# A change to a kernel

A Trainium2 kernel in raw Bass. Each change is traced through the code before it is run; then its result is given, and at the end why.

## The inputs

From the reference program:

~~~python
D_MODEL = 1024
BATCH = 1
SEQ = 256
DEPTH = 2
N_MIXERS = 2
DIFF_HEAD_DIM = 64
DIFF_HEADS = D_MODEL // (2 * DIFF_HEAD_DIM)
MOBA_HEAD_DIM = 64
MOBA_HEADS = D_MODEL // MOBA_HEAD_DIM
MOBA_BLOCK = 256
MOBA_TOPK = 3
Q_BLOCK = 128
MOBA_Q_CHUNK = 16
D_FF = 2816
N_EXPERTS = 8
TOP_K_EXPERTS = 2
D_EXPERT = 3584
NORM_EPS = 1e-6
SUBLN_EPS = 1e-5
N_DIFF_LAYERS = (DEPTH + 1) // 2
N_MOBA_LAYERS = DEPTH // 2
kernel_name = 'hybrid_diffattn_moba_moe_trunk'
_drawn_inputs = setup_inputs
def setup_inputs(seed: int = 0) -> dict:
    key = jax.random.key(seed)
    ks = jax.random.split(key, 18)
    D = D_MODEL
    nrm = jax.random.normal
    return {
        'x': nrm(ks[0], (BATCH, SEQ, D), jnp.float32),
        'norm_mix': 1.0 + 0.02 * nrm(ks[1], (DEPTH, D), jnp.float32),
        'norm_ffn': 1.0 + 0.02 * nrm(ks[2], (DEPTH, D), jnp.float32),
        'diff_w_qkv': nrm(ks[3], (N_DIFF_LAYERS, D, 3 * D), jnp.float32) * D ** -0.5,
        'diff_w_o': nrm(ks[4], (N_DIFF_LAYERS, D, D), jnp.float32) * D ** -0.5,
        'diff_lambda': 0.1 * nrm(ks[5], (N_DIFF_LAYERS, 4, DIFF_HEAD_DIM), jnp.float32),
        'diff_subln': 1.0 + 0.02 * nrm(ks[6], (N_DIFF_LAYERS, 2 * DIFF_HEAD_DIM), jnp.float32),
        'moba_w_qkv': nrm(ks[7], (N_MOBA_LAYERS, D, 3 * D), jnp.float32) * D ** -0.5,
        'moba_w_o': nrm(ks[8], (N_MOBA_LAYERS, D, D), jnp.float32) * D ** -0.5,
        'ffn_w_gate': nrm(ks[9], (N_DIFF_LAYERS, D, D_FF), jnp.float32) * D ** -0.5,
        'ffn_w_up': nrm(ks[10], (N_DIFF_LAYERS, D, D_FF), jnp.float32) * D ** -0.5,
        'ffn_w_down': nrm(ks[11], (N_DIFF_LAYERS, D_FF, D), jnp.float32) * D_FF ** -0.5,
        'moe_router': nrm(ks[12], (N_MOBA_LAYERS, D, N_EXPERTS), jnp.float32) * D ** -0.5,
        'moe_w_gate': nrm(ks[13], (N_MOBA_LAYERS, N_EXPERTS, D, D_EXPERT), jnp.float32) * D ** -0.5,
        'moe_w_up': nrm(ks[14], (N_MOBA_LAYERS, N_EXPERTS, D, D_EXPERT), jnp.float32) * D ** -0.5,
        'moe_w_down': nrm(ks[15], (N_MOBA_LAYERS, N_EXPERTS, D_EXPERT, D), jnp.float32) * D_EXPERT ** -0.5,
        'final_norm': 1.0 + 0.02 * nrm(ks[16], (D,), jnp.float32),
    }
def setup_inputs(seed=0):
    import zlib
    import numpy as np
    out = dict(_drawn_inputs(seed))
    spreads = {}
    factors = {}
    for name, (base, spread) in spreads.items():
        noise = np.random.default_rng([zlib.crc32(name.encode()), seed]).standard_normal(out[name].shape)
        drawn = base * np.exp(spread * noise) if base else spread * noise
        out[name] = __import__('jax').numpy.asarray(drawn.astype(out[name].dtype))
    for name, factor in factors.items():
        out[name] = (out[name] * factor).astype(out[name].dtype)
    return out
~~~

## The kernel

This version passes the check below. Parts that the changes do not touch are left out, as marked.

~~~python
import math
from contextlib import ExitStack
import numpy as np
import concourse.bass as bass
from concourse import mybir
F32 = mybir.dt.float32
F32R = mybir.dt.float32r
I32 = mybir.dt.int32
U32 = mybir.dt.uint32
ALU = mybir.AluOpType
ACT = mybir.ActivationFunctionType
AX = mybir.AxisListType
P = 128
GROUP = 512
RING = 7
# ... lines 16 to 21 left out
def trunk(nc, x, norm_mix, norm_ffn, diff_w_qkv, diff_w_o, diff_lambda, diff_subln, moba_w_qkv, moba_w_o,
          ffn_w_gate, ffn_w_up, ffn_w_down, moe_router, moe_w_gate, moe_w_up, moe_w_down, final_norm, out):
    _, T, D = x.shape
    TB = T // P
    KD = D // P
    FF = ffn_w_gate.shape[2]
    E, DE = moe_w_gate.shape[1], moe_w_gate.shape[3]
    W = 512
    NF = -(-FF // W)
# ... lines 31 to 34 left out
    EPS, SUB_EPS, SUB = 1e-6, 1e-5, 1.0 - (0.8 - 0.6 * math.exp(0.0))
# ... lines 36 to 45 left out
    QKV = [("qk", 0), ("v", 0), ("qk", 1), ("qk", 2), ("v", 1), ("qk", 3)]
# ... lines 47 to 49 left out
    for layer, (wqkv, wo) in enumerate(((diff_w_qkv, diff_w_o), (moba_w_qkv, moba_w_o))):
# ... lines 51 to 69 left out
    NS = len(slots)
# ... lines 71 to 105 left out
    with ExitStack() as ctx:
        def sb(name, shape, dt=F32, stack=ctx):
            return stack.enter_context(nc.sbuf_tensor(name, shape, dt))
        def sem(name):
            return ctx.enter_context(nc.semaphore(name))
# ... lines 111 to 122 left out
        xhi = sb("xhi", [P, KD, T], F32R)
        xlo = sb("xlo", [P, KD, T], F32R)
        resT = sb("resT", [P, KD, T])
        rowbuf = sb("rowbuf", [P, TB, D])
        rt = sb("rt", [P, KD, E])
        ident = sb("ident", [P, P])
# ... lines 129 to 135 stand in the diff
        rstd = sb("rstd", [P, 2, TB])
        q_scale = sb("q_scale", [P, 2, PAIRS])
        halfneg = sb("halfneg", [P, 2 * PAIRS])
        second_head = sb("second_head", [P, 1])
        score_min = sb("score_min", [P, 2, UNITS, 2])
# ... lines 141 to 168 left out
        ihi = sb("ihi", [P, KD, P], F32R)
        ilo = sb("ilo", [P, KD, P], F32R)
# ... lines 171 to 177 left out
        rt_parts = sb("rt_parts", [P, KD, 2 * E], F32R)
# ... lines 179 to 209 left out
        extra_f = sb("extra_f", [P, 4])
        extra = sb("extra", [P, 4], I32)
        psA = ctx.enter_context(nc.psum_tensor("psA", [P, 2, W], F32))
        psB = ctx.enter_context(nc.psum_tensor("psB", [P, 2, W], F32))
        psY = ctx.enter_context(nc.psum_tensor("psY", [P, 4, W], F32))
# ... lines 215 to 223 stand in the diff
        slot_full = [sem(f"slot_full{r}") for r in range(RING)]
        hi_done = sem("hi_done")
        lo_done = sem("lo_done")
        group_used = sem("group_used")
        ident_set = sem("ident_set")
        consts = sem("consts")
        scales_set = sem("scales_set")
        gains_T = sem("gains_T")
        gains_set = sem("gains_set")
# ... lines 233 to 236 left out
        sq_done = sem("sq_done")
        sq_added = sem("sq_added")
        norm_mm = sem("norm_mm")
        norm_eps = sem("norm_eps")
        norm_set = sem("norm_set")
        norm_diag = sem("norm_diag")
# ... lines 243 to 248 stand in the diff
        qk_hi = sem("qk_hi")
        qk_done = sem("qk_done")
        v_done = sem("v_done")
        score_done = sem("score_done")
        min_done = sem("min_done")
# ... lines 254 to 261 left out
        resT_set = sem("resT_set")
# ... lines 263 to 323 left out
        def half_rows(t, half):
            return t[:, :, :].rearrange("p k t -> p (k t)").rearrange("p (b h n) -> p b h n", b=TB, n=W)[:, :, half, :]
        def row_parts(t, tb):
            return t[:, :, :].rearrange("p k t -> p (k t)")[:, tb * D:(tb + 1) * D]
        def place_of(c):
            return slice(c % 2 * P, c % 2 * P + P)
# ... lines 330 to 335 left out
        def blocks(t, first, n):
            return t[:, first:first + n, :].rearrange("p k t -> p (k t)")
        def T_part(which, first, n):
            return blocks(hid_parts(first // 4)[which], first % 4, n)
# ... lines 340 to 368 left out
        def out_row(tb):
            return blocks(resT, tb * KD // TB, KD // TB)
        def n_items(eng):
            eng.wait_ge(table_set, 1)
            return eng.value_load(extra[0:1, 0:1], min_val=0, max_val=3) + E
        def slot_landed(i, j):
            last = max(s for s in range(NS) if s % RING == (NS + j) % RING)
            return i * (16 * IS // RING) + full_at[last] + 16 * (j // RING + 1)
        def used_at(i, m):
            return i * IG + (NG + m)
        ATTN = [1, 4]
        TURNS = {0: 0, 1: 4, 4: 8}
        GAIN_ROW = (0, 2 * KD, KD, 3 * KD)
        NORM_OF = {0: 0, 2: 1, 3: 2}
        ADDED = {2: 0, 3: 4}
        PARTS = [(half, tb) for half in range(2) for tb in range(TB)]
        def turned(b, q):
            if b == 0:
                return psY[:, q, :]
            return psA[:, q, :] if q < 2 else psY[:, q - 2, :]
        def raw_block(b, q):
            return psY[:, q, :] if b == 0 else blocks(resT, 2 * q, 2)
        def four(ps):
            return ps[:, :, :].rearrange("p b (a t) -> p (b a) t", t=T)
        def half_of(t, half):
            return t[:, :, half * W:(half + 1) * W]
        def half_of_bank(half):
            return psY[:, 2 - 2 * half:4 - 2 * half, :]
        sq_first, sq_next = blocks(hidT, 0, 2), blocks(hidT, 2, 2)
        raw_sq = (sq_first, sq_next, rowbuf[:, 1, 0:W], rowbuf[:, 1, W:D])
        SUMMED = 4 * 3 + 2
        def slot_bank(q):
# ... lines 401 to 408 stand in the diff
                    sp.dma_start(rt[:, :, :], moe_router[0].rearrange("(k p) e -> p k e", p=P)).then_inc(router_in, 16)
                if s >= RING:
                    sp.wait_ge(group_used, first_group[s - RING + 1])
                dst = ring[s % RING][:, 0:groups * GROUP]
                if s in paired:
                    dst = dst.rearrange("p (k a n) -> p k a n", a=2, n=T)
                    first = 0
                    if s == 0:
                        for j in range(3):
# ... lines 418 to 423 stand in the diff
                else:
                    dst = dst.rearrange("p (k n) -> p k n", n=src.shape[2])
                    sp.dma_start(dst, src).then_inc(slot_full[s % RING], 16)
            used_past = sp.alloc_register("used_past")
            sp.reg_mov(used_past, NG + GS * (1 - RING))
            def load(r, dst, src):
                sp.wait_ge(group_used, used_past)
                sp.dma_start(dst, src).then_inc(slot_full[r], 16)
                sp.reg_add(used_past, used_past, GS)
            def item(i, e):
                for j, (kind, c) in enumerate(item_slots):
                    r = (NS + j) % RING
                    if kind == "down":
                        src = moe_w_down[0][e, c * W:(c + 1) * W, :].rearrange("(g p) n -> p g n", p=P)
                    else:
                        w = moe_w_gate if kind == "gate" else moe_w_up
                        src = w[0][e, :, c * W:(c + 1) * W].rearrange("(k p) n -> p k n", p=P)
                    load(r, ring[r][:, :].rearrange("p (k n) -> p k n", n=src.shape[2]), src)
                    if j == RING:
                        sp.wait_ge(y_out, i + 1)
                        sp.dma_start(out_rows_of[bass.ds(i * P, P), :], out_row(0)).then_inc(y_stored, 16)
            with sp.Fori(0, E) as i:
                item(i, i)
            n = n_items(sp)
            with sp.If(n > E):
                sp.wait_ge(table_set, 2)
                with sp.Fori(E, n) as i:
                    e = sp.value_load(extra[0:1, bass.ds(i - (E - 1), 1)], min_val=0, max_val=E - 1)
                    item(i, e)
            r = NS % RING
            load(r, ring[r][:, :].rearrange("p (k n) -> p k n", n=W), cols(moe_w_gate[0], KD, 0, W))
            for tb in range(TB):
                sp.wait_ge(out_first, tb + 1)
                sp.wait_ge(out_rows, tb + 1)
                sp.dma_start(out[0, tb * P:(tb + 1) * P, :], out_row(tb)).then_inc(stored, 16)
            sp.wait_ge(stored, 16 * TB)
        @block.scalar
        def _(act):
            split = [0]
            def split_to(n):
                n = min(-(-n // lo_piece(n)) * lo_piece(n), NG)
                while split[0] < n:
                    m, size = split[0], hi_piece(split[0])
                    s, g = group_of[m]
                    if s == 0 and g < 6:
                        act.wait_ge(head_in[g // 2], 32)
                    elif s == 0 or g == 0:
                        act.wait_ge(slot_full[s % RING], full_at[s])
                    if m >= HL:
                        act.wait_ge(group_used, m + size - HL)
                    nc.scalar.copy(hi_of(m, size), part_of(ring, s, g, size)).then_inc(hi_done, size)
                    split[0] += size
            def squares(b, q):
                if b:
                    act.wait_ge(res_done, ADDED[b] + q + 1)
                else:
                    act.wait_ge(resT_set, q + 1)
                if q >= 2 and b:
                    act.wait_ge(sq_added, 4 * NORM_OF[b] + q - 1)
                part = raw_sq[q if b == 0 else min(q, 1)]
                nc.scalar.activation(part, blocks(resT, 2 * q, 2), ACT.Square, scale=D ** -0.5).then_inc(sq_done, 1)
            def normed_hi(b, q):
                if b == 0:
                    act.wait_ge(turn_done, q + 1)
                else:
                    act.wait_ge(res_done, ADDED[b] + q + 1)
                for a in range(2):
# ... lines 491 to 496 stand in the diff
                    bank = turned(b, q)
                    act.wait_ge(turn_done, TURNS[b] + q + 1)
                    if b == 1:
                        ins = nc.scalar.activation(blocks(xhi, 2 * q, 2), bank, ACT.Copy,
                                                   scale=gain_cols[:, 4 * KD:4 * KD + 1])
                    else:
                        ins = nc.scalar.copy(blocks(xhi, 2 * q, 2), bank)
                    ins.then_inc(xhi_done, 1)
            def exps(layer, u):
                n = UNITS * layer + u
                keys = (u % TB + 1) * P
                for i in range(2):
                    act.wait_ge(min_done, 2 * n + i + 1)
                    ins = nc.scalar.activation(probs[:, u % 2, i, 0:keys], psY[:, i, 0:keys], ACT.Exp,
# ... lines 511 to 513 left out
            def copy_probT(layer, u):
                n = UNITS * layer + u
                blocks = (u % TB + 1) * (1 if layer == 0 else 2)
# ... lines 517 to 519 left out
                nc.scalar.copy(probsT[:, u % 2, 0:blocks, :], psY[:, 2, 0:blocks * P]).then_inc(probT_out, 1)
            def head_square(u):
# ... lines 522 to 526 left out
                nc.scalar.activation(junk[:, :], rowbuf[:, tb, pair * P:(pair + 1) * P], ACT.Square,
                                     accum_out=head_ssq[:, pair // 2, at:at + 1]).then_inc(o_ssq, 1)
            def split_qk(layer, j):
# ... lines 530 to 532 left out
                for a, (dst, src) in enumerate(((q_hi, q_raw), (k_hi, k_raw))):
                    act.wait_ge(qk_raw, n + a + 1)
                    nc.scalar.copy(dst[j % 2][:, :, :], src[j % 2][:, :, :]).then_inc(qk_hi, 1)
            def copy_values(layer, idx):
                half = QKV[idx][1]
                act.wait_ge(norm_set, 2 * layer + 1)
                act.wait_ge(group_used, first_group[first_slot["qkv", layer] + idx + 1])
                ps = psA if idx % 2 == 0 else psB
                for tb in range(TB):
                    ins = nc.scalar.activation(val[:, tb, half * W:(half + 1) * W], ps[:, tb, :], ACT.Copy,
# ... lines 543 to 550 stand in the diff
            for q in range(KD // 2):
                normed_hi(0, q)
                split_to(2 * q + 2)
# ... lines 554 to 559 stand in the diff
                    split_to(first_group[s0 + 1] + 4)
                for q in range(KD // 2):
                    squares(3 * layer, q)
                for j in range(2):
                    split_to(first_group[s0 + j + 1] + AHEAD)
# ... lines 565 to 568 left out
                for t in range(STEPS):
                    if layer == 0 and t >= 3:
                        head_square(t - 3)
                    if t < FIRST_WO:
                        exps(layer, t)
                        split_to(fill_middle(layer, t) + AHEAD)
# ... lines 575 to 578 left out
                        split_to(filled[layer][t + 1] + AHEAD)
                    else:
                        if layer == 0 and t == STEPS - 1:
                            head_square(UNITS - 1)
                        split_to(filled[layer][t + 1] + AHEAD)
# ... lines 584 to 598 left out
                split_to(end)
# ... lines 600 to 602 left out
                split_to(end - 2 + AHEAD)
                for q in range(2):
                    normed_hi(2, q)
                split_to(end + AHEAD)
                for q in range(2, 4):
                    normed_hi(2, q)
                split_to(end + AHEAD + 4)
                for q in range(KD // 2):
                    squares(2, q)
                for c in range(NF):
# ... lines 613 to 616 left out
                    last = down_slot[c - 1] if 0 < c < NF - 1 else up_slot[c]
# ... lines 618 to 621 left out
                    nc.scalar.copy(flat(hid_parts(c)[0], w), flat(hidT, w)).then_inc(hhi_done, 1)
# ... lines 623 to 630 left out
            nc.scalar.copy(rt_parts[:, :, 0:E], rt[:, :, :]).then_inc(rt_split, 1)
            nc.scalar.copy(ident_r[:, :], ident[:, :])
            nc.scalar.copy(count[:, 0, :], ones[:, :])
            nc.scalar.copy(count[:, 1, :], before[:, :]).then_inc(count_set, 1)
            def item_split(i, first, last):
                for m in range(first, last, 2):
# ... lines 637 to 640 left out
                    nc.scalar.copy(hi_of(NG + m, 2), item_part(ring, j, g, 2)).then_inc(hi_done, 2)
            def gather_hi(i, q):
                act.wait_ge(gather_mm, 2 * i + (q + 1))
                for a in range(4):
                    col = GAIN_ROW[3] + 4 * q + a
# ... lines 646 to 648 left out
            def hidden_hi(i, c):
                act.wait_ge(m_hidT, i * NE + (c + 1))
                nc.scalar.copy(hhi[:, :, place_of(c)], psB[:, 1, :].rearrange("p (b t) -> p b t", t=P)).then_inc(m_hhi, 1)
            def raw_hi(first, n):
                nc.scalar.copy(T_part(0, first, n), blocks(resT, first, n)).then_inc(thi_done, n)
            def raw_square(q):
                nc.scalar.activation(raw_sq[q], blocks(resT, 2 * q, 2), ACT.Square, scale=D ** -0.5).then_inc(sq_done, 1)
            def rows_out(half):
                act.wait_ge(rowT_mm, 2 * half + 2)
                nc.scalar.copy(half_of(rowbuf, half), half_of_bank(half)).then_inc(rows_set, 1)
            def rows_hi(half):
                act.wait_ge(rows_set, half + 1)
                for tb in range(TB):
                    nc.scalar.activation(half_rows(xhi, half)[:, tb, :], rowbuf[:, tb, half * W:(half + 1) * W],
                                         ACT.Copy, scale=rstd[:, 0, tb:tb + 1]).then_inc(rowhi_done, 1)
# ... lines 664 to 678 left out
            nc.scalar.copy(logitT[:, :], psA[0:2 * E, 0, 0:T]).then_inc(logitT_out, 1)
# ... lines 680 to 689 left out
            nc.scalar.copy(pos[:, :, :], psA[:, 0, 0:3 * E].rearrange("p (b e) -> p b e", e=E)).then_inc(pos_set, 1)
# ... lines 691 to 695 left out
            with act.Fori(0, n) as i:
# ... lines 697 to 703 left out
                for c in range(NE):
# ... lines 705 to 710 left out
                    nc.scalar.activation(hid, psA[:, 0, :], ACT.Silu).then_inc(m_silu, 1)
# ... lines 712 to 725 left out
            for part, (half, tb) in enumerate(PARTS):
                act.wait_ge(add_done, part + 1)
                cs = slice(half * W, (half + 1) * W)
                nc.scalar.activation(out_row(tb)[:, cs], rowbuf[:, tb, cs], ACT.Square, scale=D ** -0.5,
                                     accum_out=ssq[:, half, tb:tb + 1]).then_inc(ssq_done, 1)
            act.wait_ge(rstd_done, 1)
            for tb in range(TB):
                act.wait_ge(out_gained, tb + 1)
                part = out_row(tb)[:, 0:W]
                nc.scalar.activation(part, part, ACT.Copy, scale=rstd[:, 1, tb:tb + 1]).then_inc(out_first, 1)
        @block.gpsimd
        def _(pool):
# ... lines 738 to 746 left out
            link(nc.gpsimd.memset(ident[:, :], 0.0))
            select(ident[:, :], 1.0, ALU.not_equal, 0, [[-1, P]], 1).then_inc(ident_set, 1)
# ... lines 749 to 767 left out
            nc.gpsimd.tensor_tensor(q_scale[:, 1, :], q_scale[:, 1, :], repeat(second_head[:, 0], 1, PAIRS),
                                    ALU.mult).then_inc(scales_set, 1)
# ... lines 770 to 772 left out
            root(0, rstd_all[:, T:T + TB])
            for q in range(4):
                pool.wait_ge(o_ssq, (q + 1) * UNITS // 4)
                at = head_rstd[:, q, :]
                link(nc.gpsimd.tensor_scalar(at, head_ssq[:, q, :], 1.0 / P, SUB_EPS, ALU.mult, ALU.add))
                nc.gpsimd.tensor_tensor(at, at, halfneg[:, 0:2 * TB], ALU.pow).then_inc(o_rstd, 1)
            for norm in range(1, 3):
                root(norm, rstd_all[:, T:T + TB])
            pool.wait_ge(turn_done, 12)
            nc.gpsimd.memset(gate_of_slot[:, :], 0.0).then_inc(gate_set, 1)
            nc.gpsimd.memset(table[:, :, 0], float(T))
            nc.gpsimd.memset(table[:, :, 1], 0.0)
            nc.gpsimd.memset(minus_block[:, :], -float(P))
            nc.gpsimd.memset(minus_one[:, :], -1.0)
            nc.gpsimd.memset(euler[:, :], math.e)
            nc.gpsimd.iota(pairs[:, :, :, 0], pattern=[[0, 2], [P, TB]], base=0, channel_multiplier=1,
                           allow_small_or_imprecise_dtypes=True)
# ... lines 790 to 797 left out
            nc.gpsimd.tensor_scalar(first_place[:, :], expert_no[:, :], float(P), None, ALU.mult)
            nc.gpsimd.tensor_scalar(jump_base[:, :], expert_no[:, :], -float(P), float(P * (E - 1)), ALU.mult,
# ... lines 800 to 810 left out
            for tb in range(TB):
                pool.dma_start(x_rows[tb * P:(tb + 1) * P, :], f(row_parts(xhi, tb))).then_inc(scratch_set, 16)
# ... lines 813 to 815 left out
            link(tt(hit[:, :, :], hit[:, :, :], repeat(over[:, 5:5 + E], 1, 3), ALU.mult))
            link(tt(hit[:, :, :], hit[:, :, :], repeat(expert_no[:, :], 1, 3), ALU.mult))
# ... lines 818 to 821 left out
            link(nc.gpsimd.tensor_scalar(jump[:, :], over_before[:, :], float(P), None, ALU.mult))
            link(tt(jump[:, :], jump[:, :], jump_base[:, :], ALU.add))
            link(nc.gpsimd.tensor_scalar(far[:, :, :], pos[:, 0:TB, :], float(P), None, ALU.is_ge))
            link(tt(far[:, :, :], far[:, :, :], repeat(jump[:, :], 1, TB), ALU.mult))
            pool.wait_ge(pick_set, 2)
            link(tt(taken[:, :, :, :], chosen[:, :, :, :], repeat(far[:, :, :], 1, 2), ALU.mult))
# ... lines 828 to 833 left out
            link(tt(wtmp[:, 0, :], wtmp[:, 0, :], rstd[:, 0, :], ALU.mult))
# ... lines 835 to 837 left out
            tt(pairs[:, 1, :, 1], pairs[:, 0, :, 1], wtmp[:, 0, :], ALU.mult).then_inc(pairs_set, 1)
# ... lines 839 to 869 left out
            for a in range(2):
                if a:
                    pool.wait_ge(back_in, 16 * TB)
                for tb in range(TB):
                    nc.gpsimd.indirect_dma_start(rowbuf[:, tb, :], None, out_rows_of[:, :],
# ... lines 875 to 883 left out
        def _(dve):
# ... lines 885 to 890 left out
            def halve_to(n):
                n = min(-(-n // lo_piece(n)) * lo_piece(n), NG)
                while halved[0] < n:
                    m, size = halved[0], lo_piece(halved[0])
                    s, g = group_of[m]
                    dve.wait_ge(hi_done, m + size)
                    nc.vector.tensor_tensor(part_of(wlo, s, g, size), part_of(ring, s, g, size), f(hi_of(m, size)),
# ... lines 898 to 909 stand in the diff
                    bank = turned(b, q)
                    dve.wait_ge(xhi_done, 4 * b + q + 1)
                    hi, lo = f(blocks(xhi, 2 * q, 2)), blocks(xlo, 2 * q, 2)
                    if b == 1:
                        ins = nc.vector.scalar_tensor_tensor(out=lo, in0=bank, scalar=gain_cols[:, 4 * KD:4 * KD + 1],
                                                             in1=hi, op0=ALU.mult, op1=ALU.subtract)
                    else:
                        ins = nc.vector.tensor_tensor(lo, bank, hi, ALU.subtract)
                    ins.then_inc(xlo_done, 1)
            def add_block(bank, q, signal, n=1):
                r = blocks(resT, 2 * q, 2)
# ... lines 921 to 926 left out
            def sum_squares(norm):
                for q in range(1, KD // 2):
# ... lines 929 to 931 left out
            def norm_column(norm):
                dve.wait_ge(norm_mm, norm + 1)
                if norm < 3:
                    dst, src = rstd_all[:, T:T + TB], psY[:, 3, T:T + TB]
                else:
                    dst, src = rstd[:, 0, :], psB[:, 0, 0:TB * 64].rearrange("p (b n) -> p b n", n=64)[:, :, 0]
                nc.vector.tensor_scalar(dst, src, EPS, None, ALU.add).then_inc(norm_eps, 1)
            def norm_diagonals(norm):
                dve.wait_ge(norm_set, norm + 1)
                for tb in range(TB):
                    ins = nc.vector.tensor_scalar(hidT[:, 3, tb * P:(tb + 1) * P], ident[:, :],
                                                  rstd_all[:, T + tb:T + tb + 1], None, ALU.mult)
                ins.then_inc(norm_diag, 1)
            def norm_spread(norm):
                dve.wait_ge(spread_mm, norm + 1)
                link(nc.vector.tensor_copy(rstd_all[:, 0:T], psY[:, 3, 0:T]))
            def copy_qk(layer, idx):
                j = QKV[idx][1]
                dve.wait_ge(group_used, first_group[first_slot["qkv", layer] + idx + 1])
                if j >= 2:
                    dve.wait_ge(score_done, UNITS * layer + 4 * (j - 1))
                ps = psA if idx % 2 == 0 else psB
                for a in range(2):
                    pair = 2 * j + a
                    ins = nc.vector.scalar_tensor_tensor(
                        out=q_raw[j % 2][:, a, :], in0=ps[:, 0, a * T:(a + 1) * T],
                        scalar=q_scale[:, layer, pair:pair + 1], in1=rstd_all[:, 0:T], op0=ALU.mult, op1=ALU.mult)
                ins.then_inc(qk_raw, 1)
                nc.vector.tensor_tensor(k_raw[j % 2][:, :, :], ps[:, 1, :].rearrange("p (a t) -> p a t", t=T),
                                        repeat(rstd_all[:, 0:T], 1, 2), ALU.mult).then_inc(qk_raw, 1)
            def halve_qk(layer, idx):
                j = QKV[idx][1]
# ... lines 964 to 969 left out
            def minima(layer, u):
# ... lines 971 to 974 left out
                for i in range(2):
                    s = psY[:, i, 0:keys]
# ... lines 977 to 979 left out
            def combine(u):
# ... lines 981 to 983 left out
                link(nc.vector.tensor_scalar(mix[:, u:u + 1], prob_sum[:, 0, u, 0:1], prob_inv[:, 0, u, 1:2],
                                             small[:, 4:5], ALU.mult, ALU.mult))
                nc.vector.scalar_tensor_tensor(
                    out=probs[:, u % 2, 0, 0:keys], in0=probs[:, u % 2, 1, 0:keys], scalar=mix[:, u:u + 1],
                    in1=probs[:, u % 2, 0, 0:keys], op0=ALU.mult, op1=ALU.add).then_inc(mixed, 1)
# ... lines 989 to 991 left out
            def output_rows(layer, u):
                pair, tb = u // TB, u % TB
                dve.wait_ge(pv_done, UNITS * layer + u + 1)
                rows_ = rowbuf[:, tb, pair * P:(pair + 1) * P]
                if layer == 0:
                    nc.vector.tensor_scalar(rows_, psY[:, 3, 0:P], prob_inv[:, 0, u, 0:1], None,
                                            ALU.mult).then_inc(o_done, 1)
                else:
                    dve.wait_ge(mixed, UNITS + u + 1)
                    nc.vector.tensor_tensor(rows_.rearrange("p (i d) -> p i d", i=2),
                                            psY[:, 3, 0:P].rearrange("p (i d) -> p i d", i=2),
                                            repeat(prob_inv[:, 1, u, :], 2, 64), ALU.mult).then_inc(o_done, 1)
            def norm_heads(q):
                dve.wait_ge(o_rstd, q + 1)
                for tb in range(TB):
                    rows_ = rowbuf[:, tb, q * T:(q + 1) * T].rearrange("p (h d) -> p h d", d=P)
# ... lines 1008 to 1020 stand in the diff
                sum_squares(2 * layer)
                halve_to(filled[layer][0])
                norm_column(2 * layer)
                if layer == 0:
                    dve.wait_ge(lam_in, 16)
                    for i in range(2):
                        ins = nc.vector.tensor_tensor_reduce(
                            out=lam_prod, in0=lam[:, 2 * i, :], in1=lam[:, 2 * i + 1, :], scale=1.0, scalar=0.0,
                            op0=ALU.mult, op1=ALU.add, accum_out=small[:, i:i + 1])
# ... lines 1030 to 1033 left out
                    nc.vector.tensor_tensor(rt[:, :, :], rt[:, :, :], repeat(gain_cols[:, 3 * KD:4 * KD], 2, E),
                                            ALU.mult).then_inc(rt_gained, 1)
                norm_diagonals(2 * layer)
                halve_to(filled[layer][0] + 4)
# ... lines 1038 to 1040 left out
                halve_to(filled[layer][0] + LO_AHEAD)
# ... lines 1042 to 1046 left out
                for t in range(STEPS):
# ... lines 1048 to 1059 left out
                    if t < STEPS - 1:
                        halve_to(fill_middle(layer, t) + LO_AHEAD)
# ... lines 1062 to 1065 left out
                    halve_to(filled[layer][t + 1] + LO_AHEAD)
# ... lines 1067 to 1100 left out
                for c in range(NF):
# ... lines 1102 to 1110 left out
                    nc.vector.tensor_tensor(here, gate_ps, factor, ALU.mult).then_inc(gate_done, 1)
# ... lines 1112 to 1114 left out
                    nc.vector.tensor_tensor(up_ps, up_ps, factor, ALU.mult).then_inc(up_done, 1)
                    dve.wait_ge(up_done, c + 1)
                    nc.vector.tensor_tensor(here, up_ps, here, ALU.mult).then_inc(hid_done, 1)
                    last = down_slot[c - 1] if 0 < c < NF - 1 else up_slot[c]
# ... lines 1119 to 1137 left out
            def raw_lo(first, n):
                dve.wait_ge(thi_done, first + n)
# ... lines 1140 to 1161 left out
            for a in range(2):
                r = resT[:, 6 + a, :]
                nc.vector.tensor_tensor(r, psB[:, 1, a * T:(a + 1) * T], r, ALU.add).then_inc(block_added, 1)
# ... lines 1165 to 1206 left out
            def gather_lo(i, q):
                dve.wait_ge(ihi_done, 2 * i + (q + 1))
                for a in range(4):
                    k, col = 4 * q + a, GAIN_ROW[3] + 4 * q + a
                    nc.vector.scalar_tensor_tensor(
                        out=ilo[:, k, :], in0=slot_bank(q)[:, a * P:(a + 1) * P], scalar=gain_cols[:, col:col + 1],
                        in1=f(ihi[:, k, :]), op0=ALU.mult, op1=ALU.subtract).then_inc(ilo_done, 1)
# ... lines 1214 to 1223 left out
            with dve.Fori(0, n) as i:
# ... lines 1225 to 1227 left out
                for c in range(NE):
# ... lines 1229 to 1237 left out
                    nc.vector.tensor_tensor(hid, psB[:, 0, :], hid, ALU.mult).then_inc(m_hid, 1)
# ... lines 1239 to 1244 left out
            for half in range(2):
                ws = slice(half * W, (half + 1) * W)
                dve.wait_ge(yhi_done, half + 1)
                nc.vector.scalar_tensor_tensor(out=ylo[:, ws], in0=psY[:, half, :], scalar=gate_of_slot[:, 0:1],
                                               in1=f(yhi[:, ws]), op0=ALU.mult, op1=ALU.subtract).then_inc(ylo_done, 1)
# ... lines 1250 to 1256 left out
            for tb in range(TB):
                dve.wait_ge(ssq_done, tb + 1)
                nc.vector.tensor_tensor(out_row(tb)[:, 0:W], rowbuf[:, tb, 0:W], gain[:, 0:W], ALU.mult).then_inc(out_gained, 1)
            dve.wait_ge(rstd_done, 1)
            for tb in range(TB):
                nc.vector.scalar_tensor_tensor(out=out_row(tb)[:, W:D], in0=rowbuf[:, tb, W:D], scalar=rstd[:, 1, tb:tb + 1],
                                               in1=gain[:, W:D], op0=ALU.mult, op1=ALU.mult).then_inc(out_rows, 1)
        @block.tensor
        def _(pe):
# ... lines 1266 to 1270 left out
            def turn_heads(b, first, last):
                for q in range(first, last):
# ... lines 1273 to 1280 left out
                    for k in range(2):
                        for tb in range(TB):
                            chunk = slice((2 * q + k) * P, (2 * q + k + 1) * P)
                            ins = nc.tensor.transpose(turned(b, q)[:, k * T + tb * P:k * T + (tb + 1) * P],
                                                      rowbuf[:, tb, chunk], ident[:, :])
                    ins.then_inc(turn_done, 1)
            def sum_norm(norm):
                pe.wait_ge(sq_added, 4 * norm + 4)
                if norm == 0:
                    pe.wait_ge(xlo_done, 4)
                total = hidT[:, 2, :]
                for tb in range(TB):
                    ins = mm(psY[:, 3, T + tb:T + tb + 1], total[:, tb * P:(tb + 1) * P], ones[:, 0:1], start=True, stop=True)
                ins.then_inc(norm_mm, 1)
            def spread_norm(norm):
                pe.wait_ge(norm_diag, norm + 1)
                mm(psY[:, 3, 0:T], ones[:, :], hidT[:, 3, :], start=True, stop=True).then_inc(spread_mm, 1)
            def cols_group(s, g, b, ps):
                n = first_group[s] + g
                pe.wait_ge(lo_done, n + 1)
                pe.wait_ge(xlo_done, 4 * b + g // 2 + 1)
                for tb in range(TB):
                    xs = slice(tb * P, (tb + 1) * P)
                    ins = three(ps[:, tb, :], xhi[:, g, xs], xlo[:, g, xs], whi_of(n), wlo_of(n),
                                g == 0, g == KD - 1)
                ins.then_inc(group_used, 1)
            def turned_group(s, g, b, ps, w=W):
                n, per = first_group[s] + g, GROUP // w
# ... lines 1309 to 1315 stand in the diff
                                    k == 0 and fb % 2 == 0, k == KD - 1, shared=True)
                ins.then_inc(group_used, 1)
            def qkv_group(layer, idx, g):
                kind, j = QKV[idx]
                if g == 0 and idx >= 2:
                    last, at = QKV[idx - 2]
                    if last == "v":
                        pe.wait_ge(v_done, 2 * layer + at + 1)
# ... lines 1324 to 1330 stand in the diff
                    sum_norm(2 * layer)
                if idx == 1 and g == (4 if layer else 5):
                    spread_norm(2 * layer)
            def rows_block(n, fb, ps, xh, xl, start, stop):
                ws = slice(fb * P, (fb + 1) * P)
                return three(ps, whi_of(n)[:, ws], wlo_of(n)[:, ws], xh, xl, start, stop, shared=True)
            def block_of(half, fb):
                return (psA, psB)[half][:, fb // 2, fb % 2 * T:(fb % 2 + 1) * T]
            def rows_group(s, g, left, out, first, last):
# ... lines 1340 to 1343 left out
                for fb in range(4):
                    ins = rows_block(n, fb, out(half, fb), xh, xl, first and k == 0 and fb % 2 == 0,
                                     last and k == k_blocks - 1)
                ins.then_inc(group_used, 1)
            def wo_group(layer, j, g):
                def attn_left(k):
                    if j == 0 and g == 0:
                        pe.wait_ge(xlo_done, 4 * ATTN[layer] + 2)
                    elif j == 1:
                        pe.wait_ge(xlo_done, 4 * ATTN[layer] + 2 + k // 2 + 1)
                    return xhi[:, 4 * j + k, :], xlo[:, 4 * j + k, :]
                rows_group(first_slot["wo", layer] + j, g, attn_left, block_of, j == 0, j == 1)
            def fill(layer, first, last):
                for n in range(first, last):
                    s, g = group_of[n]
                    if s < first_slot["wo", layer]:
                        qkv_group(layer, s - first_slot["qkv", layer], g)
                    else:
                        wo_group(layer, s - first_slot["wo", layer], g)
            def scores(layer, u):
# ... lines 1364 to 1368 left out
                for part, (q, k) in enumerate(((q_hi, k_hi), (q_hi, k_lo), (q_lo, k_hi))):
                    for i in range(2):
                        rows_ = slice(64 * i, 64 * i + 64)
                        ins = mm(psY[:, i, 0:keys], q[w][rows_, a, tb * P:(tb + 1) * P], k[w][rows_, a, 0:keys],
                                 start=part == 0, stop=part == 2)
                ins.then_inc(score_done, 1)
            def turn_probs(layer, u):
# ... lines 1376 to 1383 left out
                for i in range(1 if layer == 0 else 2):
                    for kb in range(tb + 1):
                        ins = nc.tensor.transpose(psY[:, 2, at * P:(at + 1) * P],
                                                  probs[:, u % 2, i, kb * P:(kb + 1) * P], ident[:, :])
                        at += 1
                ins.then_inc(probT_done, 1)
            def weigh_values(layer, u):
# ... lines 1391 to 1397 left out
                for i in range(heads):
                    for kb in range(tb + 1):
                        c = pair * P + i * wide
                        ins = mm(psY[:, 3, i * wide:(i + 1) * wide], probsT[:, u % 2, i * (tb + 1) + kb, :],
                                 val[:, kb, c:c + wide], start=kb == 0, stop=kb == tb)
                ins.then_inc(pv_done, 1)
            def keep_clock(n, bank=None):
# ... lines 1405 to 1427 stand in the diff
                        fill(layer, start, middle)
                        start = middle
                    if t < FIRST_WO:
                        scores(layer, t)
# ... lines 1432 to 1455 left out
                for c in range(NF + 1):
                    if c < NF:
                        if c:
                            pe.wait_ge(gate_done, c)
                        for g in range(slots[gate_slot[c]][1]):
                            turned_group(gate_slot[c], g, 2, psA, width[c])
                        if c:
                            pe.wait_ge(hid_done, c)
                        for g in range(slots[up_slot[c]][1]):
                            turned_group(up_slot[c], g, 2, psB, width[c])
# ... lines 1466 to 1469 left out
                    if c:
                        pe.wait_ge(hlo_done, c)
                        for g in range(slots[down_slot[c - 1]][1]):
                            rows_group(down_slot[c - 1], g, lambda k, c=c: [part[:, k, :] for part in hid_parts(c - 1)],
                                       lambda half, fb: psY[:, 2 * half + fb // 2, fb % 2 * T:(fb % 2 + 1) * T],
# ... lines 1475 to 1477 left out
            pe.wait_ge(xlo_done, 4 * ATTN[1] + 4)
# ... lines 1479 to 1507 left out
            logits(4, KD).then_inc(logit_mm, 1)
# ... lines 1509 to 1528 left out
            mm(psA[:, 0, 2 * E:3 * E], count[:, 0, :], member[:, 1, :], start=False, stop=True).then_inc(pos_mm, 1)
# ... lines 1530 to 1554 left out
            def item_slot_products(i, j):
# ... lines 1556 to 1562 left out
                for g in range(GS):
# ... lines 1564 to 1573 left out
                    if j == 0:
                        pe.wait_ge(ilo_done, KD * i + (g + 1))
# ... lines 1576 to 1598 left out
            pe.wait_ge(ilo_done, KD * n + KD // 2)
# ... lines 1600 to 1621 left out
~~~

## The check

Each version is built for the chip and then run in the instruction-level simulator with its race detector on. The run must end, and the outputs must be finite and agree with the reference within bounds. A version can fail by a data race, a semaphore race, a deadlock, NaN or inf, wrong values, a read of memory that it has not written, or a refusal by the build. The simulator fills memory that was never written with NaN and refuses most reads of bytes that still belong to an earlier tile. The race detector takes semaphore waits and drains, with what follows from them, as order. Queue order serves between TensorE's matmuls and transposes, except in the row-tile case below; on another engine it does not order a compute instruction's write after an earlier compute instruction's read, whatever the distance. It also counts as data races, when nothing orders them, two engines on one PSUM bank and 32-partition quadrant, reads included; two matmuls from different row tiles of one tiling mode into one bank and quadrant; and two Pool instructions in which different Q7 cores both read or both write the same 16 partitions, the cores being counted from each operand's start partition. A wait on an engine's compute instruction covers its earlier compute instructions. Most reads of SBUF or PSUM bytes last written under another tensor's name are refused, padding included.

## Change 1, to the kernel above

~~~diff
--- before.py
+++ after.py
@@ -129,7 +129,7 @@
         ones = sb("ones", [P, P])
         before = sb("before", [P, P])
         slotno = sb("slotno", [P, P])
-        gain_rows = sb("gain_rows", [40, P])
+        gain_rows = sb("gain_rows", [64, P])
         gain_cols = sb("gain_cols", [P, 40])
         small = sb("small", [P, 16])
         ssq = sb("ssq", [P, 2, TB])
@@ -215,9 +215,10 @@
         x_rows = nc.dram_tensor("x_rows", [T + 1, D], F32, kind="Internal").ap()
         out_rows_of = nc.dram_tensor("out_rows_of", [(MAX_ITEMS + 1) * P, D], F32, kind="Internal").ap()
         table_of = nc.dram_tensor("table_of", [(MAX_ITEMS + 2) * P, 2], F32, kind="Internal").ap()
-        x_in = [sem(f"x_in{tb}") for tb in range(TB)]
+        x_in = [sem(f"x_in{half}") for half in range(2)]
         head_in = [sem(f"head_in{j}") for j in range(3)]
         gains_in = sem("gains_in")
+        more_gains_in = sem("more_gains_in")
         lam_in = sem("lam_in")
         gain_in = sem("gain_in")
         router_in = sem("router_in")
@@ -243,6 +244,8 @@
         spread_mm = sem("spread_mm")
         heads_done = sem("heads_done")
         turn_done = sem("turn_done")
+        first_hi = sem("first_hi")
+        first_lo = sem("first_lo")
         xhi_done = sem("xhi_done")
         xlo_done = sem("xlo_done")
         qk_raw = sem("qk_raw")
@@ -401,8 +404,11 @@
             return psY[:, 2 + q, :]
         @block.sync
         def _(sp):
-            for tb in range(TB):
-                sp.dma_start(rowbuf[:, tb, :], x[0, tb * P:(tb + 1) * P, :]).then_inc(x_in[tb], 16)
+            def x_half(half):
+                cs = slice(half * W, (half + 1) * W)
+                for tb in range(TB):
+                    sp.dma_start(rowbuf[:, tb, cs], x[0, tb * P:(tb + 1) * P, cs]).then_inc(x_in[half], 16)
+            x_half(0)
             for s, (src, groups) in enumerate(slots):
                 if s == 2:
                     sp.dma_start(lam, diff_lambda[0].partition_broadcast(P)).then_inc(lam_in, 16)
@@ -418,6 +424,8 @@
                             ks = slice(2 * j, 2 * j + 2)
                             for a in range(2):
                                 sp.dma_start(dst[:, ks, a, :], src[:, ks, a, :]).then_inc(head_in[j], 16)
+                            if j == 0:
+                                x_half(1)
                         first = 6
                     for a in range(2):
                         sp.dma_start(dst[:, first:, a, :], src[:, first:, a, :]).then_inc(slot_full[s % RING], 16)
@@ -491,6 +499,9 @@
                     col = GAIN_ROW[NORM_OF[b]] + 2 * q + a
                     ins = nc.scalar.activation(xhi[:, 2 * q + a, :], raw_block(b, q)[:, a * T:(a + 1) * T], ACT.Copy,
                                                scale=gain_cols[:, col:col + 1])
+                    if b == 0 and a == 0:
+                        ins.then_inc(first_hi, 1)
+                        split_to(2 * q + 1)
                 ins.then_inc(xhi_done, 1)
             def heads_hi(b, first, last):
                 for q in range(first, last):
@@ -543,8 +554,8 @@
                                                scale=rstd_all[:, T + tb:T + tb + 1])
                 ins.then_inc(v_done, 1)
             act.dma_start(gain_rows[0:2 * KD, :], norm_mix.rearrange("l (k p) -> (l k) p", p=P)).then_inc(gains_in, 16)
-            act.dma_start(gain_rows[2 * KD:4 * KD, :], norm_ffn.rearrange("l (k p) -> (l k) p", p=P)).then_inc(gains_in, 16)
-            act.dma_start(gain_rows[4 * KD:4 * KD + 1, :], diff_subln[:, :]).then_inc(gains_in, 16)
+            act.dma_start(gain_rows[4 * KD:6 * KD, :], norm_ffn.rearrange("l (k p) -> (l k) p", p=P)).then_inc(more_gains_in, 16)
+            act.dma_start(gain_rows[6 * KD:6 * KD + 1, :], diff_subln[:, :]).then_inc(more_gains_in, 16)
             act.wait_ge(ident_set, 1)
             nc.scalar.copy(small[:, 8:9], ident[:, 0:1])
             act.wait_ge(gains_set, 1)
@@ -554,6 +565,7 @@
             for q in range(KD // 2):
                 act.wait_ge(xlo_done, q + 1)
                 nc.scalar.copy(blocks(resT, 2 * q, 2), psY[:, q, :]).then_inc(resT_set, 1)
+            act.wait_ge(gains_set, 2)
             for layer in range(2):
                 s0 = first_slot["qkv", layer]
                 if layer == 0:
@@ -898,12 +910,18 @@
                                             ALU.subtract).then_inc(lo_done, size)
                     halved[0] += size
             def normed_lo(b, q):
-                dve.wait_ge(xhi_done, 4 * b + q + 1)
                 for a in range(2):
+                    if b == 0 and a == 0:
+                        dve.wait_ge(first_hi, q + 1)
+                    else:
+                        dve.wait_ge(xhi_done, 4 * b + q + 1)
                     k, col = 2 * q + a, GAIN_ROW[NORM_OF[b]] + 2 * q + a
                     ins = nc.vector.scalar_tensor_tensor(
                         out=xlo[:, k, :], in0=raw_block(b, q)[:, a * T:(a + 1) * T], scalar=gain_cols[:, col:col + 1],
                         in1=f(xhi[:, k, :]), op0=ALU.mult, op1=ALU.subtract)
+                    if b == 0 and a == 0:
+                        ins.then_inc(first_lo, 1)
+                        halve_to(2 * q + 1)
                 ins.then_inc(xlo_done, 1)
             def heads_lo(b, first, last):
                 for q in range(first, last):
@@ -1008,13 +1026,16 @@
                     ins = nc.vector.tensor_tensor(rows_, rows_, repeat(head_rstd[:, q, 2 * tb:2 * tb + 2], 2, P), ALU.mult)
                 ins.then_inc(heads_done, 1)
             dve.wait_ge(gains_T, 1)
-            nc.vector.tensor_copy(gain_cols[:, 0:4 * KD], psA[:, 0, 0:4 * KD])
-            nc.vector.tensor_scalar(gain_cols[:, 4 * KD:4 * KD + 1], psA[:, 0, 4 * KD:4 * KD + 1], SUB, None,
-                                    ALU.mult).then_inc(gains_set, 1)
+            nc.vector.tensor_copy(gain_cols[:, 0:2 * KD], psA[:, 0, 0:2 * KD]).then_inc(gains_set, 1)
             dve.wait_ge(gains_set, 1)
             for q in range(KD // 2):
                 normed_lo(0, q)
                 halve_to(2 * q + 2)
+            dve.wait_ge(gains_T, 2)
+            nc.vector.tensor_copy(gain_cols[:, 2 * KD:4 * KD], psB[:, 0, 0:2 * KD])
+            nc.vector.tensor_scalar(gain_cols[:, 4 * KD:4 * KD + 1], psB[:, 0, 2 * KD:2 * KD + 1], SUB, None,
+                                    ALU.mult).then_inc(gains_set, 1)
+            dve.wait_ge(gains_set, 2)
             for layer in range(2):
                 s0 = first_slot["qkv", layer]
                 halve_to(first_group[s0 + 1] + (0 if layer else 4))
@@ -1309,7 +1330,10 @@
                 pe.wait_ge(lo_done, n + 1)
                 for kk in range(per):
                     k = per * g + kk
-                    pe.wait_ge(xlo_done, 4 * b + k // 2 + 1)
+                    if b == 0 and k % 2 == 0:
+                        pe.wait_ge(first_lo, k // 2 + 1)
+                    else:
+                        pe.wait_ge(xlo_done, 4 * b + k // 2 + 1)
                     for fb in range(w // P):
                         ws = slice(kk * w + fb * P, kk * w + (fb + 1) * P)
                         ins = three(ps[:, fb // 2, (fb % 2) * T:(fb % 2 + 1) * T], whi_of(n)[:, ws], wlo_of(n)[:, ws], xhi[:, k, :], xlo[:, k, :],
@@ -1324,7 +1348,7 @@
                     else:
                         pe.wait_ge(qk_raw, 2 * (4 * layer + at) + 2)
                 elif g == 0 and layer == 0:
-                    pe.wait_ge(gains_set, 1)
+                    pe.wait_ge(gains_set, idx + 1)
                 (cols_group if kind == "v" else turned_group)(first_slot["qkv", layer] + idx, g, 3 * layer,
                                                               psA if idx % 2 == 0 else psB)
                 if idx == 1 and g == (1 if layer else 2):
@@ -1405,23 +1429,31 @@
                 for _ in range(n):
                     nc.tensor.transpose((psB[:, 1, :] if bank is None else bank)[:, 0:P], ident[:, :], ident[:, :])
             pe.wait_ge(ident_set, 1)
-            keep_clock(22)
-            pe.wait_ge(gains_in, 16 * 3)
-            nc.tensor.transpose(psA[:, 0, 0:4 * KD + 1], gain_rows[0:4 * KD + 1, :],
-                                ident[0:4 * KD + 1, 0:4 * KD + 1]).then_inc(gains_T, 1)
+            keep_clock(8)
+            pe.wait_ge(gains_in, 16)
+            nc.tensor.transpose(psA[:, 0, 0:2 * KD], gain_rows[0:2 * KD, :], ident[0:2 * KD, 0:2 * KD]).then_inc(gains_T, 1)
+            def turn_x(half):
+                pe.wait_ge(x_in[half], 16 * TB)
+                for k in range(4 * half, 4 * half + 4):
+                    for tb in range(TB):
+                        ins = nc.tensor.transpose(psY[:, k // 2, k % 2 * T + tb * P:k % 2 * T + (tb + 1) * P],
+                                                  rowbuf[:, tb, k * P:(k + 1) * P], ident[:, :])
+                    if k % 2:
+                        ins.then_inc(turn_done, 1)
+            turn_x(0)
+            pe.wait_ge(more_gains_in, 16 * 2)
+            nc.tensor.transpose(psB[:, 0, 0:2 * KD + 1], gain_rows[4 * KD:6 * KD + 1, :],
+                                ident[4 * KD:6 * KD + 1, 4 * KD:6 * KD + 1]).then_inc(gains_T, 1)
+            keep_clock(6)
+            for g in range(2):
+                qkv_group(0, 0, g)
+            turn_x(1)
             pe.wait_ge(consts, 1)
-            for tb in range(TB):
-                pe.wait_ge(x_in[tb], 16)
-                for k in range(KD):
-                    ins = nc.tensor.transpose(psY[:, k // 2, k % 2 * T + tb * P:k % 2 * T + (tb + 1) * P],
-                                              rowbuf[:, tb, k * P:(k + 1) * P], ident[:, :])
-                    if tb == TB - 1 and k % 2:
-                        ins.then_inc(turn_done, 1)
-            keep_clock(10)
             for layer in range(2):
                 for j in range(2):
                     for g in range(GS):
-                        qkv_group(layer, j, g)
+                        if layer or j or g >= 2:
+                            qkv_group(layer, j, g)
                 for t in range(STEPS):
                     start, middle, stop = filled[layer][t], fill_middle(layer, t), filled[layer][t + 1]
                     if t == 0:
~~~

### Trace

**Step 1. The hunks.**
- `gain_rows` grows to [64, P].
- `x_in` becomes per column half; new semaphores `more_gains_in`, `first_hi`, `first_lo`.
- SP: `x_half(0)` first, `x_half(1)` after the j=0 head loads; two DMAs of 16 per semaphore.
- ACT `normed_hi`: for b=0, a=0 it increments `first_hi` and calls `split_to(2q+1)`.
- ACT gain DMAs: `norm_ffn` to rows 32:48, `diff_subln` to row 48, both on `more_gains_in`.
- ACT: `wait_ge(gains_set, 2)` after the `resT` copies.
- DVE `normed_lo`: for b=0, a=0 it waits on `first_hi`, increments `first_lo`, calls `halve_to(2q+1)`.
- DVE: gain copy split; second part reads `psB[:, 0, 0:17]`.
- PE `turned_group`: even k of b=0 waits on `first_lo`.
- PE `qkv_group`: waits `gains_set >= idx+1`.
- PE prologue: two gain transposes (psA bank 0, psB bank 0), `turn_x(half)`, groups 0 and 1 moved before `turn_x(1)`, `consts` wait moved later.

**Step 2. Constants.** T=256, TB=2, KD=8, W=512, D=1024. `psY` is [P, 4, 512] fp32; 512 fp32 are 2048 bytes, so `psY[:, q, :]` is exactly one bank on all 128 partitions. `raw_block(0, q)` is `psY[:, q, :]`; a=0 is columns 0:256, a=1 is columns 256:512 of that same bank.

**Step 3. The x loads.** `x_in[half]` receives two DMAs, 32 in all; `turn_x` waits `16 * TB` = 32, the full count. `turn_x(0)` reads `rowbuf` columns 0:512 (k=0..3), `turn_x(1)` columns 512:1024 (k=4..7). Each matches its half. `turn_done` rises after k=1, 3, 5, 7 with both tb done, to 1, 2, 3, 4, as `normed_hi(0, q)` expects with `q + 1`. PE writes banks 2 and 3 in `turn_x(1)` while ACT and DVE may read banks 0 and 1: different banks. The write of bank 1 (k=2, 3) can overlap the reads of bank 0 only. Closed by `act.wait_ge(turn_done, q + 1)`.

**Step 4. The gains.** `gains_in` now has one DMA and is waited at 16; `more_gains_in` has two and is waited at 32. The first transpose reads rows 0:16, all written. The second reads rows 32:49, written by the two DMAs, with `ident[32:49, 32:49]`, an identity block starting at partition 32; the Trainium skill, "TensorE: Matmul & The Clock Gate", allows start partitions 0/32/64/96. Rows 16:32 and 49:64 are never read in the printed lines. DVE maps psB columns 0:16 to `gain_cols` 16:32 and column 16 to 32, the old layout. `GAIN_ROW[0]` = 0, so b=0 uses columns 0..7, covered by `gains_set` = 1.

**Step 5. Row tiles.** Does the second transpose share a bank with another row tile? It is a small tile at row 32 into psB bank 0. Its neighbours are `turn_x(0)` (psY banks 0, 1) and `keep_clock(6)` (psB bank 1, full 128 rows); the first gain transpose, at row 0, goes to psA bank 0. No bank is shared. Later matmul writes of psB bank 0 (idx=1) wait on `gains_set >= 2`, which follows `gains_T >= 2`.

**Step 6. ACT and DVE for q=0.**
ACT in order:
- A1 `activation(xhi[:, 0, :], psY[:, 0, 0:256])`, `first_hi` → 1.
- A2 `split_to(1)`: waits `head_in[0] >= 32`, copies SBUF to SBUF, increments `hi_done`.
- A3 `activation(xhi[:, 1, :], psY[:, 0, 256:512])`, `xhi_done` → 1.

DVE in order:
- D1 `wait_ge(first_hi, 1)`, `scalar_tensor_tensor` with `in0=psY[:, 0, 0:256]`, `first_lo` → 1.
- D2 `halve_to(1)`: waits `hi_done`.
- D3 `wait_ge(xhi_done, 1)`, reads `psY[:, 0, 256:512]`.

D1 is after A1 through `first_hi`; D3 is after A3 through `xhi_done`. Is D1 ordered with A3?

**Step 7. D1 before A3?** ACT would need a wait that follows from `first_lo` or a later DVE increment. Between A1 and A3 lies only `split_to(1)`. Its waits are `head_in[g // 2]` or `slot_full[s % RING]` (both on DMAs) and, for `m >= HL`, `group_used`. Here m=0, the first group, and `group_used` comes from PE group 0, which itself needs `lo_done >= 1` and so this very copy; such a wait at m=0 would have blocked the passing version too. `HL`, `hi_piece` and `lo_piece` are left out; whatever the rounding, every wait in A2 is on a DMA or on a PE group. The first PE group needs `hi_done` from A2. No wait of A2 for m=0 follows from D1, and the wait at `m >= HL` is ring reuse for far later groups.

**Step 8. A3 before D1?** D1 waits only on `first_hi >= 1` and, earlier, `gains_set >= 1`. `first_hi` is A1's increment; it covers A1 and earlier ACT instructions, not A3, which comes later. So D1 (DVE read) and A3 (ACT read) are unordered, both on psY bank 0, all four quadrants. The Trainium skill, "PSUM — Partial Sum Buffer", states that a ScalarE read with a VectorE read on one bank and quadrant collides even at disjoint columns, and the check counts two engines on one bank and quadrant, reads included, as a data race. In the passing version `dve.wait_ge(xhi_done, 4 * b + q + 1)` stood before both DVE reads and kept them after both ACT reads; this hunk removed it for a=0. This is a PSUM bank conflict.

**Step 9. Other trips.** q=1: D1 reads `psY[:, 1, 0:256]` after `first_hi >= 2`, A3 reads `psY[:, 1, 256:512]` after `split_to(3)`. q=3: `first_hi >= 4`, bank 3, `split_to(7)`. The same unordered pair arises each time.

**Step 10. Deadlock?** PE runs groups 0 and 1 before `turn_x(1)`. The slot is paired; with w=512, per=1, so k=g: group 0 needs `lo_done >= 1`, `first_lo >= 1`; group 1 needs `lo_done >= 2`, `xlo_done >= 1`. All come from q=0 (`halve_to(1)`, `halve_to(2)`, ACT `split_to(1)`, `split_to(2)`), needing `turn_done >= 1` and `head_in[0]`. DVE reaches `gains_T >= 2` after q=3, which needs `turn_x(1)`, issued after those groups. idx=1 waits `gains_set >= 2`, given by DVE after q=3. ACT's wait on `gains_set >= 2` follows its `xlo_done >= 4` wait. No cycle appears.

**Step 11. Remaining reads.** The `resT` copies of `psY[:, q, :]` wait `xlo_done >= q+1`, carried by D3, which covers D1. PE's read of `xhi[:, k]`, `xlo[:, k]` for even k follows `first_lo`, hence `first_hi`. PE's group 0 write of psA bank 0 waits `gains_set >= 1`, after DVE's copy. `gains_set` and `gains_T` each have one incrementing engine. What `consts` guards is left out. DVE's read of psB bank 0 and `keep_clock` on bank 1 use different banks.

**Step 12. Weighing.** The DMA counts, gain layout and wait chains close on printed lines. The pair D1/A3 on `psY[:, q, :]` has no semaphore order on any schedule and is met at q=0, in the prologue, before any attention work. A build refusal of the 17-row transpose at partition 32 would come earlier but no cited rule forbids it. The forecast is a data race, a PSUM bank conflict between ScalarE and VectorE on psY bank 0.

Verdict before the run: it fails with a data race (chance of passing: 5 in 100).

### Result

The version failed with a data race.

~~~text
PsumBankConflict: PSUM bank conflict (core 0): DVE READ(psY) and the earlier Activation READ(psY) both use PSUM bank 4, partitions 0-31, and nothing orders them: the earlier instruction is Activation instruction #7 and engine DVE is only synchronized with Activation instructions through #5.
Prior Instruction I-452 : ACT Activation out=[dt.float32r@xhi_set+256:[[2048, 128], [1, 256]]] in=[dt.float32@psY_set+256:[[2048, 128], [1, 256]], 0, dt.float32@gain_cols_set+1:[[40, 128], [1, 1]], 0] func=ActivationFunctionType.Copy  update:S[xhi_done]++1
Current Instruction I-2006 : DVE TensorScalarPtr wait:S[first_hi]>=1 out=[dt.float32r@xlo_set:[[2048, 128], [1, 256]]] in=[dt.float32@psY_set:[[2048, 128], [1, 256]], dt.float32@gain_cols_set:[[40, 128], [1, 1]], dt.float32@xhi_set:[[2048, 128], [1, 256]]] op0=AluOpType.mult reverse0=False op1=AluOpType.subtract reverse1=False apply_transpose=False is_tensor_scalar_addr=False is_scalar_tensor_tensor=True is_tensor_tensor_scan=False negate_second_output=False  update:S[first_lo]++1
~~~

## Trying a fix

Step 8 of the trace found this. I-452 is its A3, reading `psY_set+256` and raising `xhi_done`; I-2006 is D1, waiting `first_hi` >= 1. DVE knows ACT through #5, while A3 is #7. A `first_lo` wait before A3 orders the pair for every q.

~~~diff
--- before.py
+++ after.py
@@ -503,4 +503,5 @@
                         ins.then_inc(first_hi, 1)
                         split_to(2 * q + 1)
+                        act.wait_ge(first_lo, q + 1)
                 ins.then_inc(xhi_done, 1)
             def heads_hi(b, first, last):
~~~

Each bank is then read in the order A1, D1, A3, D3, so `first_hi`, `first_lo` and `xhi_done` order every pair. D1 needs A1 and DVE's halving through 2q, whose splits ACT has already issued, so no cycle is seen. PE can still start group 0 from `first_lo`. The left-out piece helpers and the 17-row transpose at partition 32, which the build evidently accepted, remain the smaller risks of a hidden second fault. Chance of passing: 84 in 100.

The patched version passed the check.

The run confirms that the `first_lo` wait closes the race and brings no deadlock; the patched version was not run on a chip. It cures the fault: ACT's second read of each bank now follows DVE's first. Given up is ACT's freedom to read the second block before DVE has read the first. Restoring the `xhi_done` wait ahead of DVE's first read would also order the pair, but would take back the early `first_lo`.

## Why change 1 failed

The rule is stated in the check and in the Trainium skill, "PSUM — Partial Sum Buffer": two engines may not use one bank and quadrant at once, even for two reads of disjoint columns. In the earlier kernel `dve.wait_ge(xhi_done, 4 * b + q + 1)` held both DVE reads behind both ACT reads.

A run on a chip would go wrong where the two reads overlap: that page reports `PSUM_COLLISION`, status 1004 and mostly wrong reads (not run for this kernel).

The trace in hindsight. Steps 6 to 8 decided it. Step 8's "D1 waits only on `first_hi >= 1` and, earlier, `gains_set >= 1`" omits `dve.wait_ge(gains_T, 1)`; that increment precedes `turn_x(0)` and orders no ACT read. Step 7 rested in part on the left-out `HL`, `hi_piece` and `lo_piece`; the message confirms that no order exists at q=0. Step 9's claim for q=1 and q=3 rests on the same lines, and no message showed those trips. Step 11 left `consts` open; the patched version passes with that wait where the change put it. The doubt in step 12 is settled for the build: the 17-row transpose at partition 32 was accepted and stands in the patched version.

To carry over. When a wait between two engines is made finer so that one starts on part of a PSUM tile, work out the bank and quadrant of what the other engine reads or writes next; disjoint columns of one bank still collide where the quadrant is the same.
